# A change to a kernel

A Trainium2 kernel in Tile. Each change is traced through the code before it is run; then its result is given, and at the end why.

## The inputs

From the reference program:

~~~python
D_MODEL = 1024
BATCH = 1
SEQ = 512
DEPTH = 1
GRID_W = 64
CTX_LEN = 256
N_HEADS = 8
HEAD_DIM = 128
D_GDN = N_HEADS * HEAD_DIM
CONV_K = 5
GDN_CHUNK = 64
SGU_GROUPS = 8
SGU_GROUP_DIM = 128
D_SGU = SGU_GROUPS * SGU_GROUP_DIM
SGU_CHUNK = 128
ROWS_PER_CHUNK = SGU_CHUNK // GRID_W
N_EXPERT_GROUPS = 4
EXPERTS_PER_GROUP = 8
N_EXPERTS = N_EXPERT_GROUPS * EXPERTS_PER_GROUP
TOP_K = 2
D_EXPERT = 256
N_MOD = 6
EPS = 1e-6
COL_BETA = 3 * D_GDN
COL_A = COL_BETA + 2 * N_HEADS
COL_Z = COL_A + 2 * N_HEADS
COL_U = COL_Z + D_GDN
COL_V = COL_U + D_SGU
COL_GATE = COL_V + D_SGU
D_IN = COL_GATE + 2 * D_MODEL
kernel_name = 'hybrid_gdn_sgu_hmoe_dit_block'
~~~

The reference program's inputs, by name, type and shape:

~~~text
x: float32 [1, 512, 1024]
c: float32 [1, 1024]
ctx: float32 [1, 256, 1024]
c_ctx: float32 [1024]
ada_w: float32 [1, 1024, 6144]
ada_b: float32 [1, 6144]
norm_mix_g: float32 [1, 1024]
w_in: float32 [1, 1024, 8224]
conv_w: float32 [1, 5, 3072]
a_log: float32 [1, 2, 8]
dt_bias: float32 [1, 2, 8]
gdn_norm_g: float32 [1, 128]
sgu_ln_g: float32 [1, 1024]
sgu_ln_b: float32 [1, 1024]
sgu_w: float32 [1, 8, 128, 128]
sgu_b: float32 [1, 8, 128]
w_branch_a: float32 [1, 1024, 1024]
w_branch_b: float32 [1, 1024, 1024]
w_out: float32 [1, 1024, 1024]
norm_ffn_g: float32 [1, 1024]
router_group_w: float32 [1, 1024, 4]
router_group_b: float32 [1, 4]
router_expert_w: float32 [1, 1024, 32]
router_expert_b: float32 [1, 32]
expert_w1: float32 [1, 32, 1024, 256]
expert_w3: float32 [1, 32, 1024, 256]
expert_w2: float32 [1, 32, 256, 1024]
final_norm_g: float32 [1024]
~~~

## The kernel

This version passes the check below. Parts that the changes do not touch are left out, as marked.

~~~python
from contextlib import ExitStack
import numpy as np
import concourse.bass as bass
import concourse.tile as tile
from concourse import bass_utils, mybir
from concourse import bacc as _bacc
from concourse._compat import with_exitstack
F32 = mybir.dt.float32
F32R = mybir.dt.float32r
I32 = mybir.dt.int32
U32 = mybir.dt.uint32
AF = mybir.ActivationFunctionType
# ... lines 13 to 15 left out
MUL, ADD, SUB = ALU.mult, ALU.add, ALU.subtract
D = 1024
KT = 8
T = 512
# ... lines 20 to 23 left out
NCH = NCC + NLC
# ... lines 25 to 27 left out
def bc(ap, axis, n):
    shape = list(ap.shape)
    idx = [slice(None)] * len(shape)
    idx.insert(axis, None)
    shape.insert(axis, n)
    return ap[tuple(idx)].to_broadcast(shape)
class K:
    def __init__(self, ctx, tc, I, O):
        self.ctx, self.tc, self.nc, self.I, self.O = ctx, tc, tc.nc, I, O
        self.q = 0
        self.chain, self.cpos = [], 0
    def pool(self, name, bufs=1, space=None, es=None):
# ... lines 40 to 64 left out
        nc, I = self.nc, self.I
# ... lines 66 to 141 left out
    def rms_rows(self, xt, n, pool, pfx):
# ... lines 143 to 149 left out
        nc.scalar.activation(r, ps[:, :n], AF.Sqrt, scale=1.0 / D, bias=self.eps[:, 0:1])
# ... lines 151 to 158 left out
    def start(self):
        nc, I, c = self.nc, self.I, self.c
# ... lines 161 to 181 left out
        for k in range(2):
            s = c.tile([128, KT], F32, name=f"sc{k}")
            nc.vector.scalar_tensor_tensor(s, m[:, k, 8:16], 1.0, self.gmix, op0=ADD, op1=MUL)
            scs.append(s)
# ... lines 186 to 204 left out
    def gates(self):
# ... lines 206 to 222 left out
        nc.vector.tensor_tensor(a, pt[:, :, 0:8].rearrange("p n (d q) -> p n d q", d=2), bc(self.dtb, 1, NCH), op=ADD)
# ... lines 224 to 250 left out
        nc.vector.tensor_tensor(g.rearrange("p d n q -> p n d q"), sp, bc(na, 1, NCH), op=MUL)
# ... lines 252 to 300 left out
    def pair_front(self, q):
# ... lines 302 to 306 left out
        gr = F.tile([128, 2, NCH, 64], F32, tag="gr", name="gr")
        for k in range(2):
            for h in range(2):
                nc.sync.dma_start(gr[64 * h:64 * h + 64, k], bc(self.row_src(k, q, h, 0, NCH), 0, 64))
        for d in range(2):
            nc.gpsimd.tensor_tensor(gr[:, d], gr[:, d], bc(self.G[:, d, :, q], 2, 64), op=SUB)
        E = F.tile([128, NCH, 64], F32, tag="E", name="E")
        nc.vector.tensor_tensor(E, gr[:, 0], gr[:, 1], op=ALU.min)
        nc.scalar.activation(E, E, AF.Exp)
        for d in range(2):
            nc.gpsimd.tensor_tensor(gr[:, d], E, bc(self.nbeta[:, :, d, q], 2, 64), op=MUL)
        ss = {}
        for kind, base in (("k", 8), ("q", 0), ("v", 16)):
# ... lines 320 to 334 left out
            if kind != "v":
# ... lines 336 to 346 left out
                else:
                    nc.scalar.activation(r, ps[:, :nn], AF.Sqrt, bias=self.eps[:, 0:1])
                    nc.vector.reciprocal(r, r)
                    ktok, L, X = self.k_side(P, kT, r, gr)
# ... lines 351 to 358 left out
        nc.gpsimd.tensor_tensor(S[:, 1], S[:, 0], bc(self.mdn, 1, NLC), op=MUL)
        nc.gpsimd.tensor_tensor(S[:, 0], S[:, 0], bc(self.mup, 1, NLC), op=MUL)
# ... lines 361 to 367 left out
    def k_side(self, P, kT, rk, gr):
        nc, F = self.nc, self.fp
        ktok = P.tile([128, NCH, 128], F32, tag="ktok", name="ktok")
        for g in range(0, NCH, 4):
# ... lines 372 to 374 left out
            nc.vector.tensor_tensor(ktok[:, g:g + 4], pt, bc(rk[:, g:g + 4], 2, 128), op=MUL)
# ... lines 376 to 381 left out
        for n0, nn in ((0, 8), (8, 4)):
# ... lines 383 to 389 left out
            for d in range(2):
                nc.vector.tensor_tensor(L[:, n0:n0 + nn, d], pk[:, :nn], gr[:, d, n0:n0 + nn], op=MUL)
        X = self.subst(L)
        return ktok, L, X
    def subst(self, L):
# ... lines 395 to 410 left out
        for j in range(1, 31):
# ... lines 412 to 414 left out
            nc.vector.tensor_tensor(tv, bc(X[:, j + 1:, j], 2, j), bc(X[:, j, :j], 1, m), op=MUL)
# ... lines 416 to 458 left out
    def scan_step(self, c, step, d):
# ... lines 460 to 472 left out
        else:
            if not last:
                dec = P.tile([128, 2, 128], F32, tag=f"dec{d}", name="dec")
                nc.gpsimd.tensor_tensor(dec, st, bc(self.gl[:, :, d, n, q], 2, 128), op=MUL)
# ... lines 477 to 479 left out
            hops.append(i.ins)
# ... lines 481 to 486 left out
        hops.append(i.ins)
        ns = None
        if not last:
# ... lines 490 to 493 left out
            hops.append(nc.tensor.matmul(pu, c["ktok"][:, n, :], vd, start=True, stop=True).ins)
# ... lines 495 to 524 left out
    def pair_out(self, c):
# ... lines 526 to 537 left out
        nc.gpsimd.tensor_tensor(o, o, bc(r, 2, 128), op=MUL)
# ... lines 539 to 572 left out
    def sgu(self, bp, mp):
        nc, I = self.nc, self.I
# ... lines 575 to 580 left out
        nc.scalar.dma_start(t2, bc(I["bs"], 0, 128))
# ... lines 582 to 610 left out
        for g in range(8):
# ... lines 612 to 617 left out
            nc.vector.scalar_tensor_tensor(t.rearrange("p (n q) -> p n q", n=4), pm, lng[:, g:g + 1],
                                           bc(t2[:, g, :], 1, 4), op0=MUL, op1=ADD)
# ... lines 620 to 640 left out
    def col_row(self, name, col, pool, rpool=None):
# ... lines 642 to 648 left out
        row = (rpool or pool).tile([128, D], F32, name=name)
        nc.sync.dma_start(row, bc(d.rearrange("k p -> (k p)"), 0, 128))
        return row
    def load_wo(self, pool):
        nc = self.nc
        self.wo = []
        for kt in range(KT):
            raw = self.wp.tile([128, D], F32, tag="raw", bufs=3, name="woraw")
            nc.sync.dma_start(raw, self.I["wo"][128 * kt:128 * kt + 128])
            wh = pool.tile([128, D], F32R, name=f"woh{kt}")
            wl = pool.tile([128, D], F32R, name=f"wol{kt}")
            self.split(wh, wl, raw, nc.gpsimd if kt % 3 == 0 else nc.vector)
            self.wo.append((wh, wl))
    def tail_rows(self, pool):
        nc, I = self.nc, self.I
# ... lines 664 to 673 left out
        nc.scalar.dma_start(br, bc(I["br"], 0, 128))
        w3 = pool.tile([128, KT, 36], F32, name="w3")
        nc.gpsimd.tensor_tensor(w3, wr, bc(self.mods[1][:, 0, 8:16], 2, 36), op=MUL)
        nc.gpsimd.tensor_tensor(wr, wr, bc(sc, 2, 36), op=MUL)
# ... lines 678 to 682 left out
    def tail_mix(self, R3):
        nc, I, c = self.nc, self.I, self.c
# ... lines 685 to 690 left out
        h2d = self.dp.tile([T, D], F32, name="h2d")
        for n in range(4):
            x1 = op.tile([128, D], F32, tag="x1", bufs=2, name="x1")
# ... lines 694 to 716 left out
            h2 = op.tile([128, D], F32, tag="h2", bufs=self.H2, name="h2")
            ss = op.tile([128, 2], F32, tag="ss2", bufs=2, name="ss2")
            nc.scalar.activation(h2, x1, AF.Square, accum_out=ss[:, 0:1])
            nc.scalar.activation(ss[:, 1:2], ss[:, 0:1], AF.Sqrt, scale=1.0 / D, bias=self.eps[:, 0:1])
# ... lines 721 to 725 left out
            nc.scalar.dma_start(self.x1d[128 * n:128 * n + 128], x1)
# ... lines 727 to 731 left out
        self.xs = self.pool("xs")
        self.eh = self.pool("eh")
        self.xst = self.xs.tile([128, KT, 2 * T + 128], F32, name="xst")
        nc.gpsimd.memset(self.xst[:, :, 2 * T:], 0.0)
        self.route(lg)
    def first_max(self, p, w, tag, out=None):
# ... lines 738 to 742 left out
        nc.vector.tensor_tensor(eq, p, bc(mx, 2, n), op=ALU.is_equal)
        nc.vector.tensor_tensor(eq, eq, bc(w, 1, 4), op=MUL)
# ... lines 745 to 748 left out
    def route(self, lg):
# ... lines 750 to 764 left out
        row = rp.tile([128, 128], F32, name="row")
        iot(row, [[1, 128]])
        gl, le = lg[:, :, 0:4], lg[:, :, 4:36].rearrange("p n (g e) -> p n g e", g=4)
        gm, gi, geq = self.first_max(gl, w8[:, 4:8], "g")
        nc.vector.tensor_tensor(geq, geq, bc(gi, 2, 4), op=ALU.is_equal)
        t4 = rp.tile([128, 4, 4, 8], F32, name="t4")
        nc.vector.tensor_tensor(t4, le, bc(geq, 3, 8), op=MUL)
# ... lines 772 to 775 left out
        nc.vector.tensor_tensor(eq, eq, bc(i1, 2, 8), op=ALU.is_equal)
        nc.vector.scalar_tensor_tensor(li, eq, -3.0e38, li, op0=MUL, op1=ADD)
        l2, _, _ = self.first_max(li, w8, "b", ei[:, 1])
        nc.vector.scalar_tensor_tensor(ei, bc(gi, 1, 2), 8.0, ei, op0=MUL, op1=ADD)
        e8 = ei.rearrange("p k n -> p (k n)")
        OH = rp.tile([128, 8, 32], BF, name="OH")
        nc.vector.tensor_tensor(OH, bc(we, 1, 8), bc(e8, 2, 32), op=ALU.is_equal)
        LT = rp.tile([128, 8, 32], BF, name="LT")
        nc.vector.tensor_tensor(LT, bc(e8, 2, 32), bc(we, 1, 8), op=ALU.is_gt)
# ... lines 785 to 790 left out
        slot = rp.tile([128, 2, 4, 32], F32, name="slot")
        nc.vector.tensor_tensor(slot, OH.rearrange("p (k n) e -> p k n e", k=2), bc(pr, 1, 2), op=MUL)
        pos = rp.tile([128, 2, 4], F32, name="pos")
        nc.vector.tensor_reduce(pos, slot, axis=X, op=ADD)
# ... lines 795 to 804 left out
        nc.vector.tensor_tensor(ge, bc(p8, 2, 9), bc(thr, 1, 8), op=ALU.is_ge)
# ... lines 806 to 809 left out
        for i in range(0, 8, 4):
            nc.vector.tensor_tensor(ohr[:, i:i + 4], bc(row, 1, 4), bc(r8[:, i:i + 4], 2, 128), op=ALU.is_equal)
# ... lines 812 to 814 left out
        for o in range(2):
            nc.gpsimd.tensor_tensor(jt[:, o], ohj, bc(self.tokn[:, o], 2, 8), op=MUL)
# ... lines 817 to 829 left out
        for i, t in enumerate((de, ce)):
            nc.gpsimd.tensor_tensor(slot.rearrange("p k n e -> p (k n) e"), OH, bc(t, 1, 8), op=MUL)
# ... lines 832 to 841 left out
        nc.vector.tensor_tensor(eg, gl, bc(gm, 2, 4), op=SUB)
# ... lines 843 to 851 left out
        for j in range(8):
            xg = rp.tile([128, D], F32, tag="xg", bufs=self.XG, name="xg")
# ... lines 854 to 858 left out
            nc.scalar.copy(self.xst[:, 0:4, 128 * j:128 * j + 128], pt[:, 0:4])
            nc.vector.tensor_copy(self.xst[:, 4:8, 128 * j:128 * j + 128], pt[:, 4:8])
# ... lines 861 to 864 left out
    def moe_setup(self):
# ... lines 866 to 882 left out
        self.ysort = self.dp.tile([32 * CAP + 2 * T, D], F32, name="ysort")
    def zeros(self, pool):
# ... lines 885 to 891 left out
        z = bc(z, 1, 8)
        return [lambda e=e: nc.sync.dma_start(v[e:e + g, a:], z) for e in range(0, 32, g)] + \
            [lambda e=e: nc.sync.dma_start(w[e], z) for e in range(2 * T // 128)]
    def eraw_tile(self, name):
        return self.er.tile([128, 2048], F32, tag="eraw", bufs=self.ER, name=name)
    def expert_load(self, e):
        nc = self.nc
        for k in range(3):
            if (e, k) in self.eraw or (e, k) in self.parts:
                continue
            r = self.eraw_tile("eraw")
            nc.sync.dma_start(r, self.I["we"][e, k])
            self.eraw[e, k] = r
    def expert_split(self, e):
        nc = self.nc
        for k in range(3):
# ... lines 908 to 911 left out
            for h in range(2):
# ... lines 913 to 920 left out
                self.parts[e, k].append((hi, lo))
    def expert(self, e):
        nc, ew = self.nc, self.ew
# ... lines 924 to 933 left out
        xw = self.xst[:, :, win]
# ... lines 935 to 939 left out
        hid = ew.tile([128, 256], F32, tag="hid", bufs=2, name="hid")
# ... lines 941 to 944 left out
            nc.tensor.transpose(pt[:, j, :], hid[:, 128 * j:128 * j + 128], self.ident)
        hh = ew.tile([128, 2, 128], F32R, tag="hh", bufs=2, name="hh")
        hl = ew.tile([128, 2, 128], F32R, tag="hl", bufs=2, name="hl")
        nc.scalar.copy(hh, pt)
        nc.vector.tensor_tensor(hl, pt, hh.bitcast(F32), op=SUB)
        p2 = self.psm.tile([128, 2, 512], F32, tag="p2", bufs=2, name="p2")
        for h in range(2):
            w2 = lambda i: (lambda kt: parts[2][kt][i][:, 512 * h:512 * h + 512])
            self.mm3(p2[:, h, :], lambda kt: hh[:, kt, :], lambda kt: hl[:, kt, :], w2(0), w2(1), kts=2)
        y = ew.tile([128, D], F32, tag="ey", bufs=self.EY, name="ey")
        nc.vector.tensor_tensor(y, p2.rearrange("p a b -> p (a b)"), self.m5, op=MUL)
        n = nc.values_load(self.cnti[0:1, e:e + 1], engines=(ET.SP,), min_val=0, max_val=T,
                           skip_runtime_bounds_check_because="an expert has at most T tokens")
        for a, b in self.PIECES:
            kw = dict(cond=n > a) if a else {}
            nc.sync.dma_start(self.ysort[CAP * e + a:CAP * e + b], y[a:b], **kw)
    def overflow(self):
        nc, tc, ew = self.nc, self.tc, self.ew
        mx = ew.tile([1, 1], I32, name="mx")
        nc.vector.tensor_reduce(mx, self.count[0:1, :], axis=mybir.AxisListType.X, op=ALU.max)
        v = nc.values_load(mx, min_val=0, max_val=T, skip_runtime_bounds_check_because="an expert has at most T tokens")
        with tc.If(v > 128):
            pidx = ew.tile([128, 1], F32, name="pidx")
            nc.gpsimd.iota(pidx, pattern=[[0, 1]], base=0, channel_multiplier=1, allow_small_or_imprecise_dtypes=True)
            dst = ew.tile([128, 3, 32], I32, name="dst")
            tkd = self.dp.tile([2 * T + 3 * 128 + 128, 1], I32, name="tkd")
            zt = ew.tile([128, 4], I32, name="zt")
            nc.vector.memset(zt, 0)
            nc.sync.dma_start(tkd[2 * T:].rearrange("(j p) o -> p (j o)", p=128), zt)
            nc.sync.dma_start(tkd[:2 * T].rearrange("(j p) o -> p (j o)", p=128), self.tki)
            for w in range(3):
                a = ew.tile([128, 32], F32, tag="ova", name="ova")
                nc.vector.tensor_scalar(a, self.count, pidx, -128.0 * (w + 1), op0=SUB, op1=ADD)
                nc.vector.tensor_scalar(a, a, 0.0, 1048576.0, op0=ALU.is_le, op1=MUL)
                nc.vector.tensor_tensor(a, a, self.off, op=ADD)
                nc.vector.tensor_scalar(a, a, pidx, 128.0 * (w + 1) + 32 * CAP, op0=ADD, op1=ADD)
                nc.vector.tensor_copy(dst[:, w, :], a)
            for w in range(3):
                with tc.For_i(0, 32, 1) as e:
                    self.expert_dyn(e, w, dst, tkd)
    def expert_dyn(self, e, w, dst, tkd):
        nc, ew = self.nc, self.ew
        ET = mybir.EngineType
        o = nc.values_load(self.offi[0:1, bass.ds(e, 1)], engines=(ET.SP,), min_val=0, max_val=2 * T,
                           skip_runtime_bounds_check_because="a count of the 2 T assignments")
        di = ew.tile([128, 1], I32, tag="di", name="di")
        nc.vector.tensor_copy(di, dst[:, w, bass.ds(e, 1)])
        si = ew.tile([128, 1], I32, tag="dsi", name="dsi")
        nc.sync.dma_start(si, tkd[bass.ds(o + 128 * (w + 1), 128), :])
        raw = []
        for k in range(3):
            r = self.eraw_tile("draw")
            nc.sync.dma_start(r, self.I["we"][bass.ds(e, 1), k].rearrange("o p f -> (o p) f"))
            raw.append(r)
        xg = ew.tile([128, D], F32, tag="ey", bufs=self.EY, name="dxg")
        nc.gpsimd.indirect_dma_start(out=xg, out_offset=None, in_=self.h2d,
                                     in_offset=bass.IndirectOffsetOnAxis(ap=si, axis=0))
        buf = self.eraw_tile("dbuf").rearrange("p (k t) -> p k t", t=128)
        xT, hT = buf[:, 0:KT], buf[:, KT:KT + 2]
        for k in range(KT):
            pt = self.ps.tile([128, 128], F32, tag="ms", bufs=2, name="dpt")
            nc.tensor.transpose(pt, xg[:, 128 * k:128 * k + 128], self.ident)
            nc.vector.tensor_copy(xT[:, k, :], pt)
        p13 = self.ps.tile([128, 512], F32, tag="wx", bufs=2, name="dp13")
        for k in range(KT):
            nc.tensor.matmul(p13, xT[:, k, :], raw[k // 4][:, 512 * (k % 4):512 * (k % 4) + 512],
                             start=k == 0, stop=k == KT - 1)
        hid = ew.tile([128, 256], F32, tag="hid", bufs=2, name="dhid")
        nc.scalar.activation(hid, p13[:, 0:256], AF.Silu)
        nc.vector.tensor_tensor(hid, hid, p13[:, 256:512], op=MUL)
        for k in range(2):
            pt = self.ps.tile([128, 128], F32, tag="ms", bufs=2, name="dpt2")
            nc.tensor.transpose(pt, hid[:, 128 * k:128 * k + 128], self.ident)
            nc.vector.tensor_copy(hT[:, k, :], pt)
        y = ew.tile([128, D], F32, tag="ey", bufs=self.EY, name="dy")
        for h in range(2):
            p2 = self.ps.tile([128, 512], F32, tag="wx", bufs=2, name="dp2")
            for k in range(2):
                nc.tensor.matmul(p2, hT[:, k, :], raw[2][:, 1024 * k + 512 * h:1024 * k + 512 * h + 512],
                                 start=k == 0, stop=k == 1)
# ... lines 1025 to 1040 stand in the diff
                nc.gpsimd.indirect_dma_start(out=y[:, k, :], out_offset=None, in_=self.ysort,
                                             in_offset=bass.IndirectOffsetOnAxis(ap=self.posi[:, 4 * k + n:4 * k + n + 1], axis=0))
            a, x = y[:, 0, :], xs[n]
            nc.vector.scalar_tensor_tensor(a, a, self.gate[:, 0, n:n + 1], x, op0=MUL, op1=ADD)
            nc.vector.scalar_tensor_tensor(a, y[:, 1, :], self.gate[:, 1, n:n + 1], a, op0=MUL, op1=ADD)
# ... lines 1046 to 1052 stand in the diff
                if h:
                    nc.vector.tensor_scalar(a[:, hs], x[:, hs], ss[:, 1:2], None, op0=MUL)
                else:
                    nc.scalar.activation(a[:, hs], x[:, hs], AF.Copy, scale=ss[:, 1:2])
            nc.sync.dma_start(self.O["out"][128 * n:128 * n + 128], a)
    def run(self):
        nc, tc = self.nc, self.tc
        self.dp = self.pool("dram", space=DRAM)
        self.c = self.pool("const")
        self.ps = self.pool("psm", space=PSUM)
        L0, L1, L2, L3, L5, R1, R3 = (ExitStack() for _ in range(7))
        right = lambda: tc.using_default_side("right")
        self.wp = self.pool("wp", es=L1)
        self.hx = self.pool("hx", es=L0)
        self.k = self.pool("first", es=L5)
        self.consts()
        self.moe_setup()
        self.xhi = self.hx.tile([128, KT, T], F32R, name="xhi")
        self.xlo = self.hx.tile([128, KT, T], F32R, name="xlo")
        with right():
            hc = self.pool("hc", es=R1)
        self.chi = hc.tile([128, KT, TC], F32R, name="chi")
        self.clo = hc.tile([128, KT, TC], F32R, name="clo")
        self.psc = self.pool("psc", space=PSUM, es=L2)
        self.start()
        self.gates()
        L5.close()
        self.hp = self.pool("hp", es=L2)
        L4 = ExitStack()
        h1 = self.pool("hq1", es=L2)
        self.hq = [self.pool("hq0", es=L4), h1]
        with right():
            self.xp = self.pool("xp", es=R1)
            self.cp = self.pool("cp", es=R1)
            self.fp = self.pool("fp", es=R1)
        self.vd = [self.hp.tile([128, 2, 128], F32, name=f"vd{d}") for d in range(2)]
        self.Tm = [self.hq[k].tile([128, 2, NCH, 64], F32, name=f"Tm{k}") for k in range(2)]
        for t in self.vd + self.Tm:
            nc.gpsimd.memset(t, 0.0)
        self.yd, self.zd, self.ysd = {}, {}, []
        self.gd = self.dp.tile([16, 128, T], F32, name="gd")
        self.fills = [lambda q=q, h=h: self.col_z(q, h) for q in range(NP) for h in range(2)]
        self.fills += [lambda j=j: self.col_gate(j) for j in list(range(8, 16)) + list(range(8))]
        self.zero = self.zeros(self.hp)
        prev = None
        for q in range(NP):
            if prev:
                self.pair_scans(prev)
            prev = self.pair_front(q)
        R1.close()
        L4.close()
        self.pair_scans(prev)
        self.fill(100)
        es = ExitStack()
        with right():
            bp = self.pool("bp", es=es)
            mp = self.pool("mp", es=es)
        hi, lo = self.sgu(bp, mp)
        md = self.dp.tile([8, 128, T], F32, name="md")
        for j in range(8):
            t = self.branch(j, 8 + j, self.I["wb"][j], hi, lo, bp)
            nc.scalar.dma_start(md[j], t)
        es.close()
        L2.close()
        L0.close()
        with right():
            rm = self.pool("rm", es=R3)
        self.mhi = rm.tile([128, 8, T], F32R, name="mhi")
        self.mlo = rm.tile([128, 8, T], F32R, name="mlo")
        self.tail_rows(rm)
        yp = self.pool("yp", es=L3)
        yhi, ylo = self.load_split([self.yd[k // 2][:, k % 2] for k in range(8)], yp)
        for j in range(8):
            t = self.branch(j, j, self.I["wa"][j], yhi, ylo, yp)
            b = yp.tile([128, T], F32, tag="mb", bufs=2, name="mb")
            nc.scalar.dma_start(b, md[j])
            nc.vector.tensor_tensor(t, t, b, op=ADD)
            self.split(self.mhi[:, j, :], self.mlo[:, j, :], t)
        self.load_wo(rm)
        L3.close()
        L1.close()
        self.ep = self.pool("ep")
        self.x1d = self.dp.tile([T, D], F32, name="x1d")
        self.er = self.pool("er")
        self.eraw, self.parts = {}, {}
        for e in range(3):
            self.expert_load(e)
        self.tail_mix(R3)
        self.ew = self.pool("ew")
        for e in range(32):
            for k in range(4):
# ... lines 1144 to 1149 stand in the diff
         sgu_ln_g, sgu_ln_b, sgu_w, sgu_b, w_branch_a, w_branch_b, w_out, norm_ffn_g,
         router_group_w, router_group_b, router_expert_w, router_expert_b,
         expert_w1, expert_w3, expert_w2, final_norm_g):
    A = lambda t: np.ascontiguousarray(np.asarray(t))
    cm = lambda t: A(np.asarray(t).T.reshape(KT, 128, -1).transpose(1, 0, 2))
    col = lambda v: A(np.asarray(v).reshape(-1, 128).T)
    tiles = lambda w: A(np.asarray(w).reshape(KT, 128, -1, 128).transpose(2, 1, 0, 3))
    w = np.asarray(w_in)[0]
    I = {}
    I["xt"] = cm(np.asarray(x)[0])
    I["ct"] = cm(np.asarray(ctx)[0])
    cc = np.zeros((128, KT, 32), np.float32)
    cc[:, :, 0] = col(np.asarray(c)[0])
    cc[:, :, 1] = col(c_ctx)
    I["cc"] = cc
    I["adaw"] = A(np.asarray(ada_w)[0].reshape(KT, 128, 3, 2, 2, 512).transpose(2, 0, 3, 1, 4, 5))
    I["adab"] = col(np.asarray(ada_b)[0])
    I["gmix"] = col(np.asarray(norm_mix_g)[0])
    I["gffn"] = col(np.asarray(norm_ffn_g)[0])
    I["win"] = np.concatenate([tiles(w[:, :3072]), tiles(w[:, 3104:])], 0)
    wba = np.zeros((D, 128), np.float32)
    dup = np.zeros((2, 128, 2, NP), np.float32)
    for h in range(2):
        for q in range(NP):
            for d in range(2):
                src = d * H + 2 * q + h
                wba[:, 32 * h + 4 * d + q] = w[:, 3072 + 16 + src]
                wba[:, 32 * h + 8 + 4 * d + q] = w[:, 3072 + src]
                dup[0, 64 * h:64 * h + 64, d, q] = np.asarray(a_log)[0, d, 2 * q + h]
                dup[1, 64 * h:64 * h + 64, d, q] = np.asarray(dt_bias)[0, d, 2 * q + h]
    I["wba"] = tiles(wba)[0]
    I["alog"], I["dtb"] = A(dup[0]), A(dup[1])
    I["convw"] = A(np.asarray(conv_w)[0].reshape(5, 24, 128).transpose(2, 1, 0))
    I["gng"] = col(np.asarray(gdn_norm_g)[0])
    I["wst"] = A(np.asarray(sgu_w)[0].transpose(2, 0, 1))
    I["bs"] = A(np.asarray(sgu_b)[0])
    I["lng"] = col(np.asarray(sgu_ln_g)[0])
    I["lnb"] = col(np.asarray(sgu_ln_b)[0])
    I["wa"] = tiles(np.asarray(w_branch_a)[0])
    I["wb"] = tiles(np.asarray(w_branch_b)[0])
    I["wo"] = A(np.asarray(w_out)[0])
    I["x"] = A(np.asarray(x)[0])
    wr = np.concatenate([np.asarray(router_group_w)[0], np.asarray(router_expert_w)[0]], 1)
    I["wr"] = A(wr.reshape(KT, 128, 36).transpose(1, 0, 2))
    I["br"] = np.concatenate([np.asarray(router_group_b)[0], np.asarray(router_expert_b)[0]])
    I["fg"] = A(final_norm_g)
    w13 = np.concatenate([np.asarray(expert_w1)[0], np.asarray(expert_w3)[0]], 2)
    w13 = w13.reshape(32, 2, 4, 128, 512).transpose(0, 1, 3, 2, 4).reshape(32, 2, 128, 2048)
    w2 = np.asarray(expert_w2)[0].reshape(32, 2, 128, D).transpose(0, 2, 1, 3).reshape(32, 1, 128, 2048)
    I["we"] = np.concatenate([w13, w2], 1)
    return I
@with_exitstack
def tile_block(ctx: ExitStack, tc: tile.TileContext, I, O):
    K(ctx, tc, I, O).run()
def kernel(**inputs):
    arrays = pack(**inputs)
    nc = _bacc.Bacc("TRN2", target_bir_lowering=False, num_devices=1)
    I = {k: nc.dram_tensor(k, v.shape, F32, kind="ExternalInput").ap() for k, v in arrays.items()}
    out = nc.dram_tensor("out", (T, D), F32, kind="ExternalOutput").ap()
    with tile.TileContext(nc, schedule_with_timeline_sim=True) as tc:
        tile_block(tc, I, {"out": out})
    r = bass_utils.run_bass_kernel_spmd(nc, [arrays], core_ids=[0])
    return np.asarray(r.results[0]["out"]).reshape(1, T, D)
~~~

## The check

Each version is built for the chip and then run in the instruction-level simulator with its race detector on. The run must end, and the outputs must be finite and agree with the reference within bounds. A version can fail by a data race, a semaphore race, a deadlock, NaN or inf, wrong values, a read of memory that it has not written, or a refusal by the build. The simulator fills memory that was never written with NaN and refuses most reads of bytes that still belong to an earlier tile. Tile gives a tile its slot at its first write; tiles of one tag take their slots in the order in which the code first writes them, while other ready work may be reordered; a deadlock over slots is found when the kernel is built. The race detector takes semaphore waits and drains, with what follows from them, as order. Queue order serves between TensorE's matmuls and transposes, except in the row-tile case below; on another engine it does not order a compute instruction's write after an earlier compute instruction's read, whatever the distance. It also counts as data races, when nothing orders them, two engines on one PSUM bank and 32-partition quadrant, reads included; two matmuls from different row tiles of one tiling mode into one bank and quadrant; and two Pool instructions in which different Q7 cores both read or both write the same 16 partitions, the cores being counted from each operand's start partition. A wait on an engine's compute instruction covers its earlier compute instructions. Most reads of SBUF or PSUM bytes last written under another tensor's name are refused, padding included.

## Change 1, to the kernel above

~~~diff
--- before.py
+++ after.py
@@ -1025,16 +1025,17 @@
             nc.vector.tensor_tensor(y[:, 512 * h:512 * h + 512], p2, self.m5[:, 512 * h:512 * h + 512], op=MUL)
         nc.gpsimd.indirect_dma_start(out=self.ysort, out_offset=bass.IndirectOffsetOnAxis(ap=di, axis=0),
                                      in_=y, in_offset=None, bounds_check=32 * CAP + 2 * T - 1, oob_is_err=False)
+    def combine_load(self):
+        nc, I = self.nc, self.I
+        row = self.xst.rearrange("p k t -> p (k t)")
+        self.xs4 = [row[:, D * n:D * n + D] for n in range(4)]
+        self.gr = row[:, 4 * D:5 * D]
+        for n in range(4):
+            nc.sync.dma_start(self.xs4[n], self.x1d[128 * n:128 * n + 128])
+        nc.sync.dma_start(self.gr, bc(I["fg"], 0, 128))
     def combine(self):
-        nc, I, ew = self.nc, self.I, self.ew
-        gr = self.eraw_tile("fgr")[:, 0:D]
-        nc.scalar.dma_start(gr, bc(I["fg"], 0, 128))
-        xs = []
-        for n in range(0, 4, 2):
-            x = self.eraw_tile("x1r").rearrange("p (k d) -> p k d", k=2)
-            for k in range(2):
-                nc.sync.dma_start(x[:, k], self.x1d[128 * (n + k):128 * (n + k) + 128])
-                xs.append(x[:, k])
+        nc, ew = self.nc, self.ew
+        gr, xs = self.gr, self.xs4
         for n in range(4):
             y = self.eraw_tile("yk").rearrange("p (k d) -> p k d", k=2)
             for k in range(2):
@@ -1046,7 +1047,7 @@
             ss = ew.tile([128, 2], F32, tag="fss", bufs=2, name="fss")
             nc.scalar.activation(y[:, 1, :], a, AF.Square, accum_out=ss[:, 0:1])
             nc.scalar.activation(ss[:, 1:2], ss[:, 0:1], AF.Sqrt, scale=1.0 / D, bias=self.eps[:, 0:1])
-            nc.vector.tensor_tensor(x, a, gr, op=MUL)
+            (nc.gpsimd if n < 3 else nc.vector).tensor_tensor(x, a, gr, op=MUL)
             nc.vector.reciprocal(ss[:, 1:2], ss[:, 1:2])
             for h in range(2):
                 hs = slice(512 * h, 512 * h + 512)
@@ -1144,6 +1145,7 @@
                 if e + k < 32:
                     self.expert_load(e + k)
             self.expert(e)
+        self.combine_load()
         self.overflow()
         self.combine()
 def pack(x, c, ctx, c_ctx, ada_w, ada_b, norm_mix_g, w_in, conv_w, a_log, dt_bias, gdn_norm_g,
~~~

### Trace

1. The diff, hunk by hunk.
 - Hunk 1 adds `combine_load`. It makes a flat view `row` of `self.xst`, four slices `self.xs4[n]` and one slice `self.gr`. Four sync DMAs read `self.x1d` and one sync DMA reads `I["fg"]`.
 - Hunk 1 also strips `combine` of `fgr`, two `x1r` tiles (all tag `eraw`), four loads and one scalar-queue load. `gr, xs` now come from `self`.
 - Hunk 2 moves `tensor_tensor(x, a, gr, op=MUL)` to gpsimd for n = 0, 1, 2. It stays on vector for n = 3.
 - Hunk 3 calls `combine_load()` after the 32 experts and before `overflow()`.

2. Shapes of the view. `self.xst` is `[128, KT, 2 * T + 128]` = [128, 8, 1152], so the flat view is [128, 9216] floats. The slices are 0:1024, 1024:2048, 2048:3072, 3072:4096 and, for `gr`, 4096:5120. They are disjoint and end at 5120, below 9216. The view merges the whole of two adjacent free dims of a full tile, so it is contiguous, and dim 0 remains the partitions. The last slice is bytes 16384 to 20480 of 36864 per partition. Nothing leaves the tensor's row.

3. Shapes of the transfers. `self.x1d[128 * n:128 * n + 128]` is [128, 1024] for n = 0..3, with rows 0:128 up to 384:512 of `T` = 512. `bc(I["fg"], 0, 128)` on shape [1024] gives idx `[None, slice]` and shape [128, 1024], equal to the `gr` slice. Both sides are F32, so no cast occurs. The Trainium skill's DMA page ties casts to the Pool queue, and the plain copies here may go on SP. The repeated source of the broadcast is allowed there too; each destination element is named once.

4. Does an expert still read `xst` when the DMAs write it? `expert` takes `xw = self.xst[:, :, win]`. The definition of `win` and the readers of `xw` are left out. All of these accesses are traced before `combine_load`, and they name the same tile object `self.xst`, as does `row`. Tile records read-then-write pairs through the tile access history, so each DMA waits for the experts' overlapping reads. The views differ in form (3-D window against flat slice): expert 0's window touches every k block, for instance offset 1152k + window, and the slice 0:1024 meets block k = 0 only, while 1024:2048 meets the end of block 0 and the start of block 1. An overlap test in flat element positions finds these. If the window's offset lies in a register, its extent must be taken over the range, and the shape 2T + 128 fits such a window; the code that would show this is left out. The earlier writers (`nc.scalar.copy` and `nc.vector.tensor_copy` in `route`, the Pool memset of columns 2T:) are in the same history. No gap appears in the printed lines.

5. Does anything after `combine_load` still want the old contents of `xst`? `overflow` uses `self.count`, `self.off`, `self.tki`, `tkd` and `dst`. `expert_dyn` gathers its rows with `in_=self.h2d` into `xg`, transposes them into `xT` inside an `eraw` tile, and never names `xst`. `combine` names `ysort`, `posi`, `gate` and `eps`. The expert loop ended at e = 31. The old contents are dead.

6. Who writes the bytes before `combine` reads them? `xs4[n]` is fully written by its DMA and `gr` by its own, each under the name `xst`. `x1d` was written in `tail_mix` by `nc.scalar.dma_start(self.x1d[...], x1)` for all four n. That write is on the ACT queue and the read on SP; queue placement gives no order, so the semaphore must. `x1d` is a Tile DRAM tile, so the read-after-write edge is recorded. The previous reader was also on sync.

7. Loads before the `tc.If`, reads after it: can a branch or the `For_i` semaphore reset lose the completion? The If block is one scheduled unit, and a loop's back edge drains and passes barriers before the reset. The values `posi`, `gate` and the `ysort` stores of expert 31 (SP DMAs) cross the same block before being consumed in `combine`. The new loads are the same kind of pending SP DMA, and their waits are generated rather than written by hand. Whether the branch is taken does not matter to the bytes, by step 5.

8. Could the SP queue block? The five DMAs wait for the last reads of `xw` by expert 31. Those reads, and the raw loads for e = 31 (`expert_load(e + k)` guarded by `e + k < 32`), come earlier in code order. Expert 31's own computation depends on nothing after `combine_load`. `overflow`'s SP loads follow the five DMAs, and the five do not depend on them. No cycle arises.

9. Slots of tag `eraw`. Before, `combine` first wrote `fgr`, two `x1r` and four `yk`, with the first three live through the loop. Now only the four `yk` remain, each released after its output store. The requirement falls. `expert_dyn` is unchanged, with three `draw` and one `dbuf`. `xst` lives longer, in pool `xs`, opened without an `es`; no printed line allocates another tile there. No space is added.

10. The Pool multiply, legality. Operands are `x` (a slice of `xst`), `a = y[:, 0, :]` (a slice of an `eraw` tile) and `gr` (a slice of `xst`). All are SBUF, F32, [128, 1024], start partition 0. Pool has no PSUM access, and none is asked for. The output range n*1024 does not overlap 4096:5120 or `a`. With every start at partition 0, core k handles partitions 16k to 16k+15 in each operand, so neighbouring Pool computations share no partition across cores. The shared port with Vector costs time only.

11. Ordering for n = 0. Pool reads `a` after Vector's second `scalar_tensor_tensor`, and writes `x` after Vector's first one read it. Both are cross-engine edges that Tile records. The Square on ACT only reads `a` and writes `y[:, 1, :]`, disjoint from the Pool operands. Then h = 0 on ACT writes `a[:, 0:512]` and reads `x[:, 0:512]`; h = 1 on Vector writes `a[:, 512:1024]` and reads `x[:, 512:1024]`. Both must wait for the Pool instruction that wrote `x`, and that same instruction is the reader of `a`, so its completion closes the write-after-read too. Vector's overwrite after the Square's read was already needed and is also reached through `ss[:, 1:2]`, which derives from the Square's `accum_out`.

12. Middle and last trips. At n = 2 the same holds with `x` at 2048:3072. At n = 3 Vector multiplies as before, and its read of `gr` needs the DMA's wait, which Tile gives. Pool also issues the indirect gathers into later `y` tiles. A reused slot waits for the `out` store from the former `y`, and that store depends on the Pool multiply, which comes earlier in code. Slot order follows code order, so no loop forms.

13. Names. `combine` drops `I`; its remaining lines use `nc`, `ew`, `self.O` and `self.posi`. `self.xs4` does not replace the pool `self.xs`, and the `gr` in `pair_front` is a local variable. `row` in `route` is local as well. Values are unchanged: the same product a*gr is multiplied by the same reciprocal.

14. Weighing. No fault was met. The riskiest new access is the DMA write into `xst` behind the experts' window reads; it closes on `row = self.xst.rearrange(...)`, which keeps the same tile and its access history, with the unseen `win` as the remaining doubt. The forecast is that the version passes.

Verdict before the run: it passes the check (chance of passing: 88 in 100).

### Result

The version passed the check.

## Why change 1 passed

A near version deadlocked:

~~~text
DeadlockException: Deadlock detected!
Tile draw_11675 (needed by I-11629, BassTileConditionalBlock from kernel.py::966) is waiting for a slot of tag 'eraw' of pool 'er' (bufs=7); only 3 of that tag's slots are held (by fgr_11612, x1r_11614, x1r_11617), but this control-flow block can't start until as many are free as its body uses.
If the tiles on a line above must be live at the same time, raise bufs= for their tag or give some of them another tag.
  line 1214, in kernel: with tile.TileContext(nc, schedule_with_timeline_sim=True) as tc:
~~~

From that version to this one:

~~~diff
--- before.py
+++ after.py
@@ -1028,13 +1028,10 @@
     def combine_load(self):
         nc, I = self.nc, self.I
-        gr = self.eraw_tile("fgr")[:, 0:D]
-        nc.scalar.dma_start(gr, bc(I["fg"], 0, 128))
-        xs = []
-        for n in range(0, 4, 2):
-            x = self.eraw_tile("x1r").rearrange("p (k d) -> p k d", k=2)
-            for k in range(2):
-                nc.sync.dma_start(x[:, k], self.x1d[128 * (n + k):128 * (n + k) + 128])
-                xs.append(x[:, k])
-        self.gr, self.xs4 = gr, xs
+        row = self.xst.rearrange("p k t -> p (k t)")
+        self.xs4 = [row[:, D * n:D * n + D] for n in range(4)]
+        self.gr = row[:, 4 * D:5 * D]
+        for n in range(4):
+            nc.sync.dma_start(self.xs4[n], self.x1d[128 * n:128 * n + 128])
+        nc.sync.dma_start(self.gr, bc(I["fg"], 0, 128))
     def combine(self):
         nc, ew = self.nc, self.ew
~~~

The easiest break is slots held across the conditional block. `self.combine_load()` runs before `self.overflow()`, and its data is read only in `combine`, so its tiles stay live across `with tc.If(v > 128):`. That body allocates from tag `eraw`: `expert_dyn` takes three `draw` and one `dbuf`, and it is traced in three `For_i` loops.

The near version put `fgr` and two `x1r` tiles in that tag. Its message shows 3 of 7 slots held, and a block that "can't start until as many are free as its body uses". The holders are released only after reads in `combine`, behind the block, so the wait is a cycle. The body's count is not printed. Four slots were free, so it must exceed 4, and it is at most 7, since this version builds with the same body; likely the twelve tiles traced in the three loops rotate through all 7 slots, where one call's four would have fitted.

Here `row = self.xst.rearrange("p k t -> p (k t)")` carries the loads in a tile that already has its slot. They take no `eraw` slot, so nothing they hold is needed by the block. The overwrite is sound because no printed line after the experts reads the old `xst`, and the same tile's access history orders the DMAs after the experts' reads. The deciding rule, slots free before a control-flow block starts, comes from the message.

The trace in hindsight. The forecast was right. One detail of step 9 is false, without effect on the forecast: in the old `combine` the first `x1r` tile served only n = 0 and 1, so it was not live through the whole loop. Steps 2 to 5 decided the reuse of `xst`: slices end at 5120 of 9216, and the old contents are dead. Step 9 counted the removed `eraw` tiles correctly but compared only `combine` before and after; it did not ask what would be held across `tc.If`, the risk the near run exposes. Step 7 looked at that block for semaphores only, and step 8 for queue waits only. Step 12's slot reuse is moot among the `yk` tiles: four of them fit in the 7 slots the message prints. Step 4 rested on the left-out `win`; the pass settles that doubt for the race detector, not for the chip.

To carry over. When loads are moved ahead of a Tile conditional block and read after it, check which pool tags they hold across it against the slots that the block's whole body may use of those tags, up to their `bufs`, not against one iteration's count.
